# A change to a kernel

A Trainium2 kernel in raw Bass. Each change is traced through the code before it is run; then its result is given, and at the end why.

## The inputs

From the reference program:

~~~python
D_MODEL = 1024
BATCH = 1
SEQ = 512
DEPTH = 2
MEM_LEN = 256
D_FF = 2816
FFN_RES = 0.5
EPS = 1e-6
MIX_W = D_MODEL
CONV_W = D_MODEL // 4
CONV_LEN = 3
HG_HEAD_DIM = 64
HG_W = 3 * D_MODEL // 8
HG_HEADS = HG_W // HG_HEAD_DIM
HG_EXP_CLIP = 80.0
RW_HEAD_DIM = 64
RW_W = MIX_W - CONV_W - HG_W
RW_HEADS = RW_W // RW_HEAD_DIM
RW_DECAY_RANK = 64
RW_A_RANK = 64
RW_G_RANK = 128
RW_PROJ = 3 * RW_W + RW_DECAY_RANK + RW_A_RANK + RW_G_RANK
RW_SPLITS = (RW_W, 2 * RW_W, 3 * RW_W, 3 * RW_W + RW_DECAY_RANK, 3 * RW_W + RW_DECAY_RANK + RW_A_RANK)
RW_DECAY_SCALE = 0.606531
RW_GN_EPS = 64e-5
CONV_PROJ = 3 * CONV_W
HG_PROJ = 4 * HG_W
IN_W = CONV_PROJ + HG_PROJ + RW_PROJ
CHUNK = 64
XA_HEADS = 4
XA_HEAD_DIM = D_MODEL // XA_HEADS
DEPTH_2 = 1
A_HEADS = 4
A_QK_DIM = 64
A_V_DIM = 2 * A_QK_DIM
B_HEADS = 4
B_HEAD_DIM = 64
DILATED_PATTERNS = ((128, 1), (512, 4), (2048, 16))
DILATED_BLK = 128
C_HEADS = 4
C_HEAD_DIM = 64
IDX_HEADS = 8
IDX_DIM = 64
TOPK_MAX = 256
def setup_inputs(seed=0):
    out = dict(first_inputs(seed))
    for name, value in second_inputs(seed + 1).items():
        if name != "x":
            out[name + "_2"] = value
    return out
def setup_inputs(seed=0):
    import zlib
    import numpy as np
    out = dict(_drawn_inputs(seed))
    spreads = {}
    factors = {'conv_b': 3.071,
     'hgrn_lb_logits': 6.726,
     'hgrn_norm': 4.168,
     'rwkv_k_k': 6.96,
     'rwkv_ln_w': 4.694,
     'xattn_norm': 8.0,
     'mem_norm': 7.561,
     'ffn2_norm': 3.686,
     'lam_q1_2': 5.905,
     'lam_k1_2': 5.002,
     'norm_mem_2': 5.256,
     'norm_memkv_2': 3.691,
     'conv_b_2': 11.724,
     'lam_q2_2': 3.824,
     'lam_k2_2': 3.001}
    for name, (base, spread) in spreads.items():
        noise = np.random.default_rng([zlib.crc32(name.encode()), seed]).standard_normal(out[name].shape)
        drawn = base * np.exp(spread * noise) if base else spread * noise
        out[name] = jnp.asarray(drawn.astype(out[name].dtype))
    for name, factor in factors.items():
        out[name] = (out[name] * factor).astype(out[name].dtype)
    return out
~~~

## The kernel

This version passes the check below. Parts that the changes do not touch are left out, as marked.

~~~python
from contextlib import ExitStack, contextmanager
import math
import numpy as np
import concourse.bass as bass
from concourse import mybir
F32 = mybir.dt.float32
F32R = mybir.dt.float32r
I32 = mybir.dt.int32
ALU = mybir.AluOpType
ACT = mybir.ActivationFunctionType
AX = mybir.AxisListType
P = 128
D = 1024
S = 512
L = 2
MEM = 256
DFF = 2816
KD = D // P
KF = DFF // P
C = 64
NCH = S // C
# ... lines 22 to 26 left out
RING = 5
KEPT = 3
# ... lines 29 to 64 left out
    two = lambda m: np.concatenate([m, m], 0).astype(np.float32)
# ... lines 66 to 77 left out
def reach():
# ... lines 79 to 87 left out
    count = (dist <= 128).astype(int) + (dist % 4 == 0) + (dist % 16 == 0)
# ... lines 89 to 91 left out
def stage(nc, *signals):
    with ExitStack() as held:
        sems = [held.enter_context(nc.semaphore(name)) for name in signals]
        with nc.Block(no_gpsimd_drain=True) as block:
            yield (block, *sems)
        first, last = min(s.num for s in sems), max(s.num for s in sems)
        nc.all_engine_barrier(sems_to_clear=range(first, last + 1))
def chain(engine, sem):
    count = [0]
    def link(instruction):
        instruction.then_inc(sem, 1)
        count[0] += 1
        engine.wait_ge(sem, count[0])
# ... lines 105 to 107 left out
class Core:
    def __init__(self, nc, held):
        self.nc = nc
        at = (nc.sbuf_base + 31) // 32 * 32
# ... lines 112 to 116 left out
        self.xa = sb("xa_hi", [P, KD, S], at, F32R), sb("xa_lo", [P, KD, S], at + KD * kb2, F32R)
        self.spare = sb("spare", [P, 2 * KD * S], at)
# ... lines 119 to 126 left out
        self.ring, self.w_hi, self.w_lo = [], [], []
# ... lines 128 to 158 left out
        self.ps = held.enter_context(nc.psum_tensor("ps", [P, 8, 512], F32))
        self.loaded = [held.enter_context(nc.semaphore(f"loaded{j}")) for j in range(RING)]
        self.n_loaded = [0] * RING
# ... lines 162 to 168 stand in the diff
        at = self.layer * NV1 + VEC1[name][0] + k
        return self.vec1[:, at:at + 1]
# ... lines 171 to 174 left out
    def load_block(self, sp, j, block):
        rows, row, width = block
        sp.dma_start(self.ring[j][:, 0:width], rows[row]).then_inc(self.loaded[j], 16)
# ... lines 178 to 181 left out
def rms_norm(core, src, gain, n_tok=S, dst=None, parts=None):
# ... lines 183 to 186 left out
    with stage(nc, "squared", "summed", "rooted", "inverted", "scaled", "upper", "lower") as (
            block, squared, summed, rooted, inverted, scaled, upper, lower):
        @block.scalar
        def _(act):
            for k in range(KD):
                act.activation(sq[:, k * n_tok:(k + 1) * n_tok], src(k), ACT.Square).then_inc(squared, 1)
            act.wait_ge(summed, 1)
            act.activation(root, core.ps[:, 0, 0:n_tok], ACT.Sqrt, bias=core.eps(), scale=1.0 / D).then_inc(rooted, 1)
            if parts:
                for k in range(KD):
                    act.wait_ge(scaled, k + 1)
                    act.activation(parts[0][:, k, :], whole[:, k, :], ACT.Copy).then_inc(upper, 1)
        @block.tensor
        def _(pe):
            for k in range(KD):
                pe.wait_ge(squared, k + 1)
                last = pe.matmul(core.ps[:, 0, 0:n_tok], core.c("ones"), sq[:, k * n_tok:(k + 1) * n_tok],
                                 start=(k == 0), stop=(k == KD - 1))
            last.then_inc(summed, 1)
        @block.vector
        def _(dve):
            dve.wait_ge(rooted, 1)
            dve.reciprocal(root, root).then_inc(inverted, 1)
            dve.wait_ge(inverted, 1)
            for k in range(KD):
                to = whole[:, k, :] if parts else dst(k)
                dve.scalar_tensor_tensor(to, src(k), gain(k), root, ALU.mult, ALU.mult).then_inc(scaled, 1)
            if parts:
                for k in range(KD):
                    dve.wait_ge(upper, k + 1)
                    dve.tensor_tensor(parts[1][:, k, :], whole[:, k, :], parts[0][:, k, :].bitcast(F32),
                                      ALU.subtract).then_inc(lower, 1)
class Stream:
    def __init__(self, core, halved, parted, used):
# ... lines 221 to 226 stand in the diff
            last = {j: max((n for n, at in enumerate(self.slot) if at == j), default=j - RING) for j in range(part.slots)}
            j = min(last, key=last.get)
            self.before.append(last[j])
            self.slot.append(j)
            self.plan.append(block)
        return part
    def sync(self, sp, then=(), aside=None):
        core, total = self.core, len(self.plan)
        self.values += core.ahead
        for n in range(len(core.ahead), total):
            if aside is not None:
# ... lines 238 to 240 left out
            self.values.append(core.load_block(sp, self.slot[n], self.plan[n]))
        core.ahead = []
        for j, block in enumerate(then):
# ... lines 244 to 266 stand in the diff
            if ready is not None:
                ready(k)
            x_hi, x_lo = x(k)
            hi, lo = core.w_hi[j][:, k * P:(k + 1) * P], core.w_lo[j][:, k * P:(k + 1) * P]
# ... lines 271 to 298 left out
        self.core, self.sems = core, dict(zip(names, sems))
        self.stream = Stream(core, self["halved"], self["parted"], self["used"])
# ... lines 301 to 307 left out
class Norm:
    def __init__(self, phase, gain, parts, constants=None):
        self.phase, self.gain, self.parts, self.constants = phase, gain, parts, constants
# ... lines 311 to 314 left out
    def scalar(self, act, k):
        ph, core = self.phase, self.phase.core
# ... lines 317 to 319 left out
        act.activation(self.parts[0][:, k, :], core.resid[:, k, :], ACT.Copy, scale=self.gain(k)).then_inc(ph["upper"], 1)
    def vector(self, dve, k):
        ph, core = self.phase, self.phase.core
# ... lines 323 to 328 left out
        dve.wait_ge(ph["upper"], self.base + k + 1)
        dve.scalar_tensor_tensor(self.parts[1][:, k, :], core.resid[:, k, :], self.gain(k),
                                 self.parts[0][:, k, :].bitcast(F32), ALU.mult, ALU.subtract).then_inc(ph["lower"], 1)
    def tensor_sum(self, pe):
        ph, core = self.phase, self.phase.core
# ... lines 334 to 338 left out
        ph, core = self.phase, self.phase.core
# ... lines 340 to 342 left out
        ph, core = self.phase, self.phase.core
# ... lines 344 to 348 left out
class TwoNorms(Norm):
# ... lines 350 to 353 left out
        self.columns = phase.core.small[:, 104:108]
    def scalar(self, act, k):
        super().scalar(act, k)
        ph, core = self.phase, self.phase.core
# ... lines 358 to 361 left out
        ph, core = self.phase, self.phase.core
# ... lines 363 to 371 left out
        ph, core = self.phase, self.phase.core
# ... lines 373 to 375 left out
        ph, core = self.phase, self.phase.core
# ... lines 377 to 382 left out
        ph, core = self.phase, self.phase.core
# ... lines 384 to 386 left out
        ph, core = self.phase, self.phase.core
        act.wait_ge(ph["step"], 2)
        act.activation(core.total2, core.total2, ACT.Sqrt, bias=core.eps(),
                       scale=1.0 / D).then_inc(ph["rooted2"], 1)
    def scalar_columns(self, act):
        ph = self.phase
        act.wait_ge(ph["lined_up"], 1)
        act.activation(self.columns, ph.core.ps[:, 7, 0:4], ACT.Copy).then_inc(ph["columned"], 1)
    def vector_root(self, dve):
        ph, core = self.phase, self.phase.core
# ... lines 397 to 404 left out
        ph, core = self.phase, self.phase.core
# ... lines 406 to 411 left out
        core = self.phase.core
# ... lines 413 to 431 left out
    def __init__(self, phase, its_blocks, banks, norm=None):
        self.phase, self.core, self.blocks, self.banks, self.norm = phase, phase.core, its_blocks, banks, norm
# ... lines 434 to 462 left out
class Gated(Part):
# ... lines 464 to 471 left out
        ph = self.phase
# ... lines 473 to 481 left out
        ph, p = self.phase, self.base + i // 2
# ... lines 483 to 489 left out
    def rest(self, dve, p):
        ph, k = self.phase, p - self.base
        dve.wait_ge(ph["hid_upper"], p + 1)
        dve.tensor_tensor(self.core.hid_lo[:, k, :], self.prod[:, p % 2, :], self.core.hid_hi[:, k, :].bitcast(F32),
                          ALU.subtract).then_inc(ph["hidden"], 1)
    def vector(self, dve, i):
        ph, core, p = self.phase, self.core, self.base + i // 2
        self.done(dve, i)
        ps = core.ps[:, self.bank(i), :]
# ... lines 499 to 510 left out
class ConvGated(Part):
    def __init__(self, phase, its_blocks, norm, x, first_half):
# ... lines 513 to 519 left out
        spare = self.core.spare
# ... lines 521 to 526 left out
        ph = self.phase
# ... lines 528 to 534 left out
        ph, n = self.phase, self.base + i
# ... lines 536 to 550 left out
    def upper(self, act, p):
        ph = self.phase
        act.wait_ge(ph["whole"], p + 1)
        act.activation(self.core.hid_hi[:, p - self.base // 2, :], self.prod[:, p % 2, :],
                       ACT.Copy).then_inc(ph["hid_upper"], 1)
    def taps(self, dve, i):
        ph, n = self.phase, self.base + i
# ... lines 558 to 567 left out
    def rest(self, dve, p):
        ph, core, k = self.phase, self.core, p - self.base // 2
        dve.wait_ge(ph["hid_upper"], p + 1)
        dve.tensor_tensor(core.hid_lo[:, k, :], self.prod[:, p % 2, :], core.hid_hi[:, k, :].bitcast(F32),
                          ALU.subtract).then_inc(ph["hidden"], 1)
    def vector(self, dve, i):
        ph, core, n = self.phase, self.core, self.base + i
# ... lines 575 to 591 left out
    def __init__(self, phase, its_blocks, k_tiles, x, scale, then=None, banks=(4, 5, 6), source=None, first_banks=None):
# ... lines 593 to 596 left out
        ph = self.phase
# ... lines 598 to 612 left out
        ph, core = self.phase, self.core
# ... lines 614 to 621 left out
class Project(Part):
    def __init__(self, phase, its_blocks, banks, norm, x, dst, n_tok=S, source=None, first_banks=None, root=None, known=None):
        super().__init__(phase, its_blocks, banks, norm)
        self.x, self.dst, self.n_tok, self.source, self.first_banks = x, dst, n_tok, source, first_banks
        self.root, self.known, self.told = phase.core.root[:, :] if root is None else root, known, "projected"
        self.base = phase.take(self.told, self.n)
    def tensor_all(self, pe, aside=None):
        ph, ring = self.phase, len(self.banks)
        for i in range(self.n):
            if i >= ring:
                pe.wait_ge(ph[self.told], self.base + i - ring + 1)
# ... lines 633 to 645 left out
class Values(Part):
    def __init__(self, phase, its_blocks, x, tok_tiles, dst, bank_of, columns, columned, first_banks=None):
        super().__init__(phase, its_blocks, ())
        self.columns, self.columned = columns, columned
        self.x, self.tok_tiles, self.dst, self.bank_of, self.first_banks = x, tok_tiles, dst, bank_of, first_banks
        self.base = phase.take("copied", 2 * tok_tiles)
    def tensor_all(self, pe):
        ph, core = self.phase, self.core
        for n in range(self.n):
            g, b = divmod(n, 4)
# ... lines 656 to 662 stand in the diff
                    x_hi, x_lo = [x[:, 2 * b + k, t * P:(t + 1) * P] for x in self.x]
                    hi, lo = (a[slot][:, k * 512:(k + 1) * 512] for a in (core.w_hi, core.w_lo))
                    pe.matmul(out, x_hi, hi, start=(b + k == 0), stop=False)
# ... lines 666 to 681 left out
class MixIn(Project):
    slots, AHEAD, LORA = 3, 2, 3
    def __init__(self, phase, io, layer, norm, first_banks):
        core = phase.core
# ... lines 686 to 709 left out
        ph, core = self.phase, self.core
# ... lines 711 to 747 left out
    def scalar_aside(self, act, i, link):
        ph, core = self.phase, self.core
# ... lines 750 to 773 left out
        if i >= 18:
# ... lines 775 to 778 left out
            act.activation(self.z[n % 2][:, 1:S + 1], p, ACT.Copy, scale=self.vec("mu", ORDER[i] - RR)).then_inc(
# ... lines 780 to 804 left out
        ph, p = self.phase, self.core.big[:, ORDER[i], :]
# ... lines 806 to 812 left out
        ph, core, p = self.phase, self.core, self.core.big
# ... lines 814 to 843 left out
                dve.tensor_tensor_scan(three(self.b)[:, m], core.c("runs"), three(self.t2)[:, m], 0.0, ALU.mult,
                                       ALU.add).then_inc(ph["cum"], 1)
# ... lines 846 to 881 left out
class Recurrence:
    TURN_V, TURN_K, SCORES, UPDATES, INSIDE, ACROSS = 9, 10, 11, 12, 24, 25
    def __init__(self, phase, mix):
        core = phase.core
        self.phase, self.core, self.mix = phase, core, mix
# ... lines 887 to 893 left out
        self.att, self.kv, self.o = u[8], u[3].rearrange("p (f c) -> p f c", c=NCH), three(u[2])
        self.falls, self.state = u[0], u[7]
    def level(self, i):
        n, late = divmod(i - self.SCORES, 2)
        return (n, late) if 0 <= n <= len(LEVELS) else (None, None)
    def out_at(self, m, h, c):
        at = (4 * m + c // 2) % 8 * C
        return self.core.ps[half(h), 4 + c % 2 + m // 2 * 2, at:at + C]
    def tensor(self, pe, i):
        ph, ps = self.phase, self.core.ps
# ... lines 904 to 916 left out
        n, late = self.level(i)
# ... lines 918 to 944 left out
        if i == self.ACROSS:
            pe.wait_ge(ph["h_inside"], 1)
            state = self.state.rearrange("p (m e c) -> p m e c", m=3, c=NCH)
# ... lines 948 to 955 left out
    def scalar(self, act, i):
        ph, ps = self.phase, self.core.ps
# ... lines 958 to 965 left out
        n, late = self.level(i)
# ... lines 967 to 970 left out
        if i == self.ACROSS + 1:
            for m in range(3):
                act.wait_ge(ph["h_crossed"], 2 if m < 2 else 3)
                dst = self.o[:, m, :].rearrange("p (q r t) -> p r q t", r=2, t=C)
# ... lines 975 to 978 left out
        ph, size = self.phase, LEVELS[n]
# ... lines 980 to 987 left out
        ph = self.phase
# ... lines 989 to 994 left out
        ph, ps = self.phase, self.core.ps
# ... lines 996 to 1005 left out
        for bank in range(4):
# ... lines 1007 to 1010 left out
    def vector(self, dve, i, link):
        ph = self.phase
        n, late = self.level(i)
# ... lines 1014 to 1019 left out
        row = lambda a, m: a[:, m * S:(m + 1) * S]
# ... lines 1021 to 1031 left out
    def blank(self, pool):
        ph = self.phase
# ... lines 1034 to 1039 left out
        core, big = phase.core, phase.core.big
        self.phase, self.core, self.mix = phase, core, mix
# ... lines 1042 to 1053 left out
        ph, core, ps, mix = self.phase, self.core, self.core.ps, self.mix
# ... lines 1055 to 1097 left out
        ph = self.phase
# ... lines 1099 to 1113 left out
        ph, core, ps, mix = self.phase, self.core, self.core.ps, self.mix
# ... lines 1115 to 1148 left out
        ph = self.phase
# ... lines 1150 to 1152 left out
            dve.tensor_tensor_scan(self.m(self.cum, m), self.core.c("runs"), self.m(self.mix.log_w, m), 0.0, ALU.mult,
                                   ALU.add).then_inc(ph["p_cum"], 1)
    def vector(self, dve):
        ph, core, ps, mix = self.phase, self.core, self.core.ps, self.mix
# ... lines 1157 to 1191 left out
class Select:
    WEIGHTS, SCORES, PER_BLOCK = 6, 7, 4
# ... lines 1194 to 1197 left out
        core = phase.core
        self.phase, self.core = phase, core
        self.first, self.n_projected = first, n_projected
# ... lines 1201 to 1207 left out
        ph, d = self.phase, n - self.first
# ... lines 1209 to 1218 left out
        at = (i - self.SCORES) * self.PER_BLOCK
        return range(at, at + self.PER_BLOCK) if 0 <= at < self.n_parts else ()
    def tensor(self, pe, i):
        ph, core, ps = self.phase, self.core, self.core.ps
# ... lines 1223 to 1239 left out
        ph, ps = self.phase, self.core.ps
# ... lines 1241 to 1248 left out
        ph, core, n_rounds = self.phase, self.core, TOPK // 8
# ... lines 1250 to 1321 left out
        self.phase, self.core, self.dram, self.gain = phase, phase.core, dram, gain
# ... lines 1323 to 1326 left out
        self.row, self.columns = self.core.big[:, 18, 0:MEM], self.core.big[:, 18, MEM:MEM + 2]
# ... lines 1328 to 1333 left out
        ph = self.phase
# ... lines 1335 to 1341 left out
        ph, ps = self.phase, self.core.ps
# ... lines 1343 to 1365 left out
class Attend:
    def __init__(self, phase, q, mk, mv, parts, n_projected, n_copied):
        self.phase, self.core, self.q, self.mk, self.mv, self.parts = phase, phase.core, q, mk, mv, parts
# ... lines 1369 to 1379 left out
        ph, ps = self.phase, self.core.ps
# ... lines 1381 to 1392 left out
        ph, ps = self.phase, self.core.ps
# ... lines 1394 to 1401 left out
        ph, ps = self.phase, self.core.ps
# ... lines 1403 to 1439 left out
        ph, ps = self.phase, self.core.ps
# ... lines 1441 to 1453 left out
    def lower(self, dve, h, d):
        ph, n = self.phase, 2 * h + d
        dve.wait_ge(ph["o_upper"], n + 1)
        dve.tensor_tensor(self.parts[1][:, n, :], self.core.ps[:, self.gathered_bank(h, d), :],
                          self.parts[0][:, n, :].bitcast(F32), ALU.subtract).then_inc(ph["o_lower"], 1)
# ... lines 1459 to 1486 left out
    def take_turned(self, act, h, k):
        ph = self.phase
        act.wait_ge(ph["turned"], 2 * h + k + 1)
        act.activation(self.prob_t[:, h % 2, k, :], self.core.ps[:, self.turned_bank(h, k), :],
                       ACT.Copy).then_inc(ph["turned_out"], 1)
    def upper(self, act, h, d):
        ph, n = self.phase, 2 * h + d
        act.wait_ge(ph["gathered_o"], n + 1)
        act.activation(self.parts[0][:, n, :], self.core.ps[:, self.gathered_bank(h, d), :],
                       ACT.Copy).then_inc(ph["o_upper"], 1)
# ... lines 1497 to 1525 left out
class GroupNorm:
    EARLY, LATE = (0, 1, 2, 3, 4), (5, 6, 7)
# ... lines 1528 to 1566 left out
class HeadNorm:
    EARLY, LATE = (4, 5, 6, 7), (0, 1, 2, 3)
# ... lines 1569 to 1608 left out
                                     ALU.mult).then_inc(ph["y_normed"], 1)
class Mixed:
    BEGUN = 4
# ... lines 1612 to 1621 stand in the diff
        st, late = self.phase.stream, self.late
        self.upper(act, late.EARLY[0])
        st.split_hi(act, 0)
        for k in late.EARLY[1:]:
            self.upper(act, k)
        st.split_hi(act, 1)
        late.scalar_squares(act)
# ... lines 1629 to 1637 left out
    def vector_all(self, dve, memory):
        st, late = self.phase.stream, self.late
        self.lower(dve, late.EARLY[0])
        st.split_lo(dve, 0)
        for k in late.EARLY[1:]:
            self.lower(dve, k)
        late.vector_first(dve)
        for n in (1, 2):
            st.split_lo(dve, n)
        late.vector_invert(dve)
        st.split_lo(dve, 3)
        late.vector_last(dve)
# ... lines 1650 to 1656 stand in the diff
        for i in range(self.BEGUN):
            st.some(pe, out.first + i, late.EARLY, out.x, to(i), None if i else ready, closes=False)
            if i == 0:
                late.tensor_sums(pe)
            if i == 1:
                late.tensor_spread(pe)
        for i in range(self.BEGUN):
            st.some(pe, out.first + i, late.LATE, out.x, to(i), None if i else ready,
# ... lines 1665 to 1767 left out
def half(h):
    return slice(C * h, C * h + C)
# ... lines 1770 to 1801 left out
def take_updates(act, ps, kv, taken, base):
    dst = kv.rearrange("p f (b q r) -> p b q r f", b=2, r=2)
    for bank in range(4):
        r, b = divmod(bank, 2)
        act.activation(dst[:, b, :, r, :], ps[:, base + bank, 0:384].rearrange("p (q f) -> p q f", q=2),
                       ACT.Copy).then_inc(taken, 1)
# ... lines 1808 to 1810 left out
    return ps[half(r), 4 * r + 2 * h + n // 8, n % 8 * C:(n % 8 + 1) * C]
def rwkv(core):
# ... lines 1813 to 1819 stand in the diff
    dec = core.small[:, 32:56]
    chunks = lambda x: x.rearrange("p (m c t) -> p m c t", m=3, c=NCH)
# ... lines 1822 to 1831 left out
    with stage(nc, "made", "masked", "made_i", "inverse", "eyed", "blank", "made_x", "took_x",
# ... lines 1833 to 1859 left out
        def _(pe):
# ... lines 1861 to 1868 left out
            for q in range(NCH // 2):
# ... lines 1870 to 1874 left out
                last.then_inc(made, 1)
# ... lines 1876 to 1884 left out
            for n in range(n_merge):
                x, more, here, there = xs[n % 2], n < n_merge - 1, base(n), base(n + 1)
# ... lines 1887 to 1896 left out
                pe.wait_ge(blank, n + 1)
# ... lines 1898 to 1940 left out
        def _(act):
            act.activation(inv.rearrange("p (n t) -> p n t", t=C), core.c("eye").unsqueeze(1).to_broadcast([P, U3 // C, C]),
                           ACT.Copy).then_inc(eyed, 1)
            def clear(n):
                zeros = core.c("eye")[:, 0:1].unsqueeze(1).to_broadcast([P, U3 // 2 // sizes[n], sizes[n]])
                act.activation(columns(xs[n % 2], 1, sizes[n]), zeros, ACT.Copy, scale=0.0).then_inc(blank, 1)
            clear(0)
            clear(1)
            for n in range(n_merge):
                changed = (lambda t: columns(t, 1, sizes[n - 1])) if n else lambda t: t
                for g in range(2):
                    act.wait_ge(made_tt, 2 * n + g + 1)
                    act.activation(changed(turned_of(g)), changed(turned_in(base(n + 1), g)), ACT.Copy).then_inc(took_tt, 1)
                if n + 2 < n_merge:
                    act.wait_ge(made_v, 2 * (n + 1))
                    clear(n + 2)
            act.wait_ge(made_tt, 2 * n_merge + 2)
            act.activation(of_head(final_t, 1), row(base(n_merge) + 2, 0, 12), ACT.Copy).then_inc(took_tt, 1)
        @block.vector
        def _(dve):
# ... lines 1961 to 1967 left out
            for q in range(NCH // 2):
                dve.wait_ge(made, q + 1)
# ... lines 1970 to 1976 left out
            for n, size in enumerate(sizes):
                more, here, there = n < n_merge - 1, base(n), base(n + 1)
# ... lines 1979 to 1986 left out
                if more:
                    for g in range(2):
                        dve.wait_ge(made_v, 2 * n + g + 1)
                        to, more_of = cut(pairs(inv, g), 0, size), cut(two_banks(there, g), 0, size)
# ... lines 1991 to 1994 left out
                else:
                    dve.wait_ge(made_tt, 2 * n_merge + 2)
                    dve.tensor_copy(of_head(final_t, 0), row(there, 0, 12)).then_inc(took_tt, 1)
# ... lines 1998 to 2010 stand in the diff
        solved_of = lambda base, h: ps[:, base + 2 * h:base + 2 * h + 2, 0:384]
        of_head = lambda x, h: x[:, h * U3 // 2:(h + 1) * U3 // 2].rearrange("p (b t) -> p b t", b=2)
# ... lines 2013 to 2015 left out
        out_at = lambda m, h, c: ps[half(h), c % 2 + m // 2 * 2, (4 * m + c // 2) % 8 * C:((4 * m + c // 2) % 8 + 1) * C]
# ... lines 2017 to 2020 left out
        m3 = lambda x: x.rearrange("p (m e) -> p m e", m=3)
# ... lines 2022 to 2029 left out
        def _(pe):
# ... lines 2031 to 2036 left out
            pe.wait_ge(taken_s, 2)
# ... lines 2038 to 2044 left out
            last.then_inc(joined, 1)
            pe.wait_ge(taken_1, 2)
            solve(4, final_t, lambda m, h, c: att_of(q1, m, h, c), solved)
            pe.wait_ge(scaled_w, 4)
            for m, h, c in each():
                last = pe.matmul(out_at(m, h, c), att_of(from_state, m, h, c), att_of(rb, m, h, c), start=True, stop=True)
            last.then_inc(read_out, 1)
            pe.wait_ge(taken_v, 2)
# ... lines 2053 to 2058 left out
            last.then_inc(updated, 1)
            pe.wait_ge(grown_r, 3)
            for m, h, c in each():
                pe.matmul(out_at(m, h, c), token(v_n, m, h, c), att_of(rk, m, h, c), start=(m % 2 == 0 and c < 2),
                          stop=False)
            for m, h, c in each():
# ... lines 2065 to 2099 stand in the diff
                               ps[:, 4 + 2 * r + b, q0 * 192:(q0 + n) * 192].rearrange("p (q f) -> p q f", q=n),
                               ACT.Copy).then_inc(taken_kv, 1)
            act.wait_ge(out_0, 1)
            act.wait_ge(crossed, 1)
            for m in range(2):
# ... lines 2105 to 2110 stand in the diff
            dve.wait_ge(joined, 1)
            to = onto_state.rearrange("p (b q r) f -> p b q r f", b=2, r=2)
            for r, b, q0, n in ((1, 0, 0, 2), (0, 0, 1, 1), (0, 1, 0, 2), (1, 1, 0, 1)):
                before = 4 * b + 2 * q0 + r - 1
                dve.tensor_tensor(
                    to[:, b, q0:q0 + n, r, :].rearrange("p q (m e) -> p q m e", m=3),
                    ps[:, 2 * r + b, q0 * 192:(q0 + n) * 192].rearrange("p (q m e) -> p q m e", q=n, m=3),
                    dv[:, :, before:before + 2 * n - 1:2].rearrange("p m q -> p q m").unsqueeze(3).to_broadcast([P, n, 3, C]),
                    ALU.mult).then_inc(scaled_w, 1)
            dve.wait_ge(read_out, 1)
            for m in range(3):
                to = ar[:, 1, m].rearrange("p (q r) t -> p r q t", r=2)
                dve.tensor_tensor(to, to, tile_out(m), ALU.add).then_inc(grown_r, 1)
            dve.wait_ge(grown_r, 3)
# ... lines 2125 to 2139 stand in the diff
IK_BLOCK = VN
QT = S // P
def block2_attention(core):
# ... lines 2143 to 2160 left out
    with stage(nc, "scored", "topped", "exped", "inverted", "shared", "turned", "turned_out", "gathered",
# ... lines 2162 to 2165 left out
        def _(pe):
            def scores(n):
                h, i = units[n]
                q, k = tiles(h)
                if n >= 2:
                    pe.wait_ge(topped, 2 * (n - 1))
                for w in range(2):
                    pe.matmul(ps[:, 2 * (n % 2) + w, 0:(i + 1) * P], big[half(w), q, i * P:(i + 1) * P],
                              big[half(w), k, 0:(i + 1) * P], start=True, stop=True).then_inc(scored, 1)
            def turn(n):
                h, i = units[n]
                for t in range(n_turns[n], n_turns[n + 1]):
                    pe.wait_ge(shared, t + 1)
                    if t >= 2:
                        pe.wait_ge(turned_out, t - 1)
                    for k in range(i + 1):
                        last = pe.transpose(ps[:, 4 + t % 2, k * P:(k + 1) * P],
                                            probs[:, n % 4, t - n_turns[n], k * P:(k + 1) * P], core.c("ident"))
                    last.then_inc(turned, 1)
            def gather(n):
                h, i = units[n]
                pe.wait_ge(turned_out, n_turns[n + 1])
                if n >= 2:
                    pe.wait_ge(stored, n - 1)
                bank, t = 6 + n % 2, n_turns[n]
                for k in range(i + 1):
                    cols = slice(k * P, (k + 1) * P)
                    if apart[n]:
                        for w in range(2):
                            at = (2 * A_HEADS + h + w - 4) * C
                            last = pe.matmul(ps[half(w), bank, 0:P], v_n[:, k, at:at + C], turned_sb[:, (t + w) % 4, cols],
                                             start=(k == 0), stop=(k == i))
                    else:
                        last = pe.matmul(ps[:, bank, 0:P], v_n[:, k, h * P:(h + 1) * P], turned_sb[:, t % 4, cols],
                                         start=(k == 0), stop=(k == i))
                last.then_inc(gathered, 1)
            for n in range(3):
                scores(n)
            for n in range(len(units)):
                if n + 3 < len(units):
                    scores(n + 3)
                turn(n)
                if n:
                    gather(n - 1)
            gather(len(units) - 1)
        @block.vector
        def _(dve):
# ... lines 2213 to 2256 left out
        def _(act):
            def exps(n):
                h, i = units[n]
                width = (i + 1) * P
                for w in range(2):
                    act.wait_ge(topped, 2 * n + w + 1)
                    s = probs[:, n % 4, w, 0:width]
                    act.activation(s, s, ACT.Exp, scale=-1.0, bias=stats[:, n % 4, w, 0:1],
                                   accum_out=stats[:, n % 4, w, 1:2]).then_inc(exped, 1)
            def store(n):
                h, i = units[n]
                act.wait_ge(gathered, n + 1)
                to = h if h < 4 else 4 + (h - 4) // 2
                act.activation(out[:, to, i * P:(i + 1) * P], ps[:, 6 + n % 2, 0:P], ACT.Copy).then_inc(stored, 1)
            exps(0)
            exps(1)
            for n in range(len(units)):
                if n + 2 < len(units):
                    exps(n + 2)
                h, i = units[n]
                for t in range(n_turns[n], n_turns[n + 1]):
                    act.wait_ge(turned, t + 1)
                    act.activation(turned_sb[:, t % 4, 0:(i + 1) * P], ps[:, 4 + t % 2, 0:(i + 1) * P],
                                   ACT.Copy).then_inc(turned_out, 1)
                if n:
                    store(n - 1)
            store(len(units) - 1)
# ... lines 2284 to 2299 left out
class Setup:
# ... lines 2301 to 2386 left out
    def vector_rest(self, dve):
        ph, core, lam = self.phase, self.core, self.lam
        count = [L + 1]
# ... lines 2390 to 2430 left out
def begin(core, io):
    nc = core.nc
    names = Phase.SIGNALS + Phase.MIXERS + Setup.SIGNALS
    with stage(nc, *names) as (block, *sems):
# ... lines 2435 to 2440 left out
        def _(sp):
            def beside(sp, n):
                if n == RING:
                    setup.sync_rest(sp)
                if n == ffn.parts[1].first + KD:
                    setup.sync_bias(sp)
                mix.sync(sp, n)
            setup.sync(sp)
            phase.stream.sync(sp, blocks(io["mix_out"], 0, KD * P, KEPT), beside)
            sp.wait_ge(core.bias_kept, 16)
            sp.wait_ge(phase["lora"], 32)
            sp.dma_start(core.skewed.rearrange("p (h x) -> p h x", h=HEADS),
                         core.rows.unsqueeze(0).to_broadcast([P, HEADS, REACH])).then_inc(core.bias_kept, 16)
        @block.gpsimd
        def _(pool):
            mix.recurrence.blank(pool)
        @block.tensor
        def _(pe):
            ffn.parts[0].tensor_all(pe, setup.tensor)
            setup.tensor_ready(pe)
            for part in ffn.parts[1:]:
                part.tensor_all(pe)
            mix.tensor_all(pe)
        @block.scalar
        def _(act):
            first_scalar(act)
            act.wait_ge(phase["guarded"], 2)
            ffn.parts[0].scalar_all(act, setup.scalar)
            for part in ffn.parts[1:]:
                part.scalar_all(act)
            mix.scalar_all(act)
        @block.vector
        def _(dve):
            setup.vector_guards(dve)
            first_vector(dve)
            ffn.parts[0].vector_all(dve, setup.vector_steps)
            for part in ffn.parts[1:]:
                part.vector_all(dve)
            mix.vector_all(dve)
def between(core, io, layer):
# ... lines 2481 to 2483 left out
    with stage(nc, *names) as (block, *sems):
# ... lines 2485 to 2494 left out
        if last:
            then = blocks(io["w_out"], 0, KD * P, KEPT)
            n_mixed = phase.given["mixed"]
            order = [*range(IQ, IQ + 4), IK_BLOCK, IK_BLOCK + 1, *range(IQ)]
# ... lines 2499 to 2513 left out
        def _(sp):
            attention.sync(sp)
            phase.stream.sync(sp, then, select.sync if last else mix.sync)
            sp.wait_ge(phase["shifted" if last else "lora"], 16 * (HEADS // 2 if last else 2))
        if not last:
            @block.gpsimd
            def _(pool):
                mix.recurrence.blank(pool)
        @block.tensor
        def _(pe):
            attention.tensor_all(pe)
            ffn2.tensor_all(pe)
            if last:
                w_in.tensor_all(pe)
                values.tensor_all(pe)
            else:
                ffn1.tensor_all(pe)
                mix.tensor_all(pe)
        @block.scalar
        def _(act):
            attention.scalar_all(act)
            ffn2.scalar_all(act)
            if last:
                w_in.scalar_all(act)
                values.scalar_all(act)
            else:
                ffn1.scalar_all(act)
                mix.scalar_all(act)
        @block.vector
        def _(dve):
            attention.vector_all(dve)
            ffn2.vector_all(dve)
            if last:
                w_in.vector_all(dve)
                values.vector_all(dve, lambda dve, n: select.vector(dve, w_in.n + n))
            else:
                ffn1.vector_all(dve)
                mix.vector_all(dve)
def finish(core, io, out):
# ... lines 2553 to 2555 left out
    with stage(nc, *names, "ended", "stored") as (block, *sems, ended, stored):
# ... lines 2557 to 2564 left out
        def _(sp):
            attention.sync(sp)
            phase.stream.sync(sp)
            for k in range(KD):
                sp.wait_ge(ended, k + 1)
                sp.dma_start(out[:, k, :], core.resid[:, k, :]).then_inc(stored, 16)
            sp.wait_ge(stored, 16 * KD)
        @block.tensor
        def _(pe):
            attention.tensor_all(pe)
            ffn.tensor_all(pe)
            last.tensor_sum(pe)
        @block.scalar
        def _(act):
            attention.scalar_all(act)
            ffn.scalar_all(act)
            last.scalar_root(act)
        @block.vector
        def _(dve):
            attention.vector_all(dve)
            ffn.vector_all(dve)
            last.vector_root(dve)
            for k in range(KD):
                h = core.resid[:, k, :]
                dve.scalar_tensor_tensor(h, h, last.gain(k), core.root[:, :], ALU.mult, ALU.mult).then_inc(ended, 1)
# ... lines 2590 to 2654 left out
~~~

## The check

Each version is built for the chip and then run in the instruction-level simulator with its race detector on. The run must end, and the outputs must be finite and agree with the reference within bounds. A version can fail by a data race, a semaphore race, a deadlock, NaN or inf, wrong values, a read of memory that it has not written, or a refusal by the build. The simulator fills memory that was never written with NaN and refuses most reads of bytes that still belong to an earlier tile.

## Change 1, to the kernel above

~~~diff
--- before.py
+++ after.py
@@ -162,7 +162,7 @@
         self.rows = nc.dram_tensor("bias_rows", (HEADS, REACH), F32, kind="Internal").ap()
         self.skewed = nc.dram_tensor("skewed", (P, HEADS * REACH), F32, kind="Internal").ap()
         self.bias_kept = held.enter_context(nc.semaphore("bias_kept"))
-        self.ahead = []
+        self.ahead, self.made = [], 0
     def c(self, name):
         return self.const[:, CONST[name][0]:CONST[name][0] + CONST[name][1]]
     def v1(self, name, k):
@@ -221,6 +221,7 @@
         self.core, self.halved, self.parted, self.used = core, halved, parted, used
         self.plan, self.values = [], []
         self.slot, self.before = [], []
+        self.made, core.made = core.made, 0
     def add(self, part):
         part.first = len(self.plan)
         for block in part.blocks:
@@ -244,23 +245,26 @@
             sp.wait_ge(self.used, max(n for n in range(total) if self.slot[n] == j) + 1)
             core.ahead.append(core.load_block(sp, j, block))
     def split_hi(self, act, n):
-        if n >= len(self.plan):
+        if not self.made <= n < len(self.plan):
             return
         core, j, width = self.core, self.slot[n], self.plan[n][2]
         act.wait_ge(core.loaded[j], self.values[n])
         act.activation(core.w_hi[j][:, 0:width], core.ring[j][:, 0:width], ACT.Copy).then_inc(self.halved, 1)
     def split_lo(self, dve, n):
-        if n >= len(self.plan):
+        if not self.made <= n < len(self.plan):
             return
         core, j, width = self.core, self.slot[n], self.plan[n][2]
-        dve.wait_ge(self.halved, n + 1)
+        dve.wait_ge(self.halved, n + 1 - self.made)
         dve.tensor_tensor(core.w_lo[j][:, 0:width], core.ring[j][:, 0:width], core.w_hi[j][:, 0:width].bitcast(F32),
                           ALU.subtract).then_inc(self.parted, 1)
+    def wait_parted(self, pe, n):
+        if n >= self.made:
+            pe.wait_ge(self.parted, n + 1 - self.made)
     def multiply(self, pe, n, k_tiles, x, out, ready=None, aside=None):
         self.some(pe, n, range(k_tiles), x, out, ready, aside).then_inc(self.used, 1)
     def some(self, pe, n, tiles, x, out, ready=None, aside=None, opens=True, closes=True):
         core, j = self.core, self.slot[n]
-        pe.wait_ge(self.parted, n + 1)
+        self.wait_parted(pe, n)
         for k in tiles:
             if aside is not None:
                 aside(k)
@@ -656,7 +660,7 @@
             if b == 0 and self.first_banks is not None:
                 self.first_banks(pe, g)
             slot = self.phase.stream.slot[self.first + n]
-            pe.wait_ge(ph["parted"], self.first + n + 1)
+            self.phase.stream.wait_parted(pe, self.first + n)
             for t in range(self.tok_tiles):
                 out = core.ps[:, self.bank_of(g, t), :]
                 for k in range(2):
@@ -1612,10 +1616,16 @@
     def __init__(self, phase, late):
         self.phase, self.core, self.late = phase, phase.core, late
         self.order = late.EARLY + late.LATE
+        self.made = len(late.EARLY) if phase.stream.made else 0
+    def count(self, k):
+        return self.order.index(k) + 1 - self.made
     def upper(self, act, k):
-        act.activation(self.core.xa[0][:, k, :], self.core.y[:, k, :], ACT.Copy).then_inc(self.phase["y_upper"], 1)
+        if self.count(k) > 0:
+            act.activation(self.core.xa[0][:, k, :], self.core.y[:, k, :], ACT.Copy).then_inc(self.phase["y_upper"], 1)
     def lower(self, dve, k):
-        dve.wait_ge(self.phase["y_upper"], self.order.index(k) + 1)
+        if self.count(k) <= 0:
+            return
+        dve.wait_ge(self.phase["y_upper"], self.count(k))
         dve.tensor_tensor(self.core.xa[1][:, k, :], self.core.y[:, k, :], self.core.xa[0][:, k, :].bitcast(F32),
                           ALU.subtract).then_inc(self.phase["y_lower"], 1)
     def scalar_all(self, act, memory):
@@ -1650,7 +1660,10 @@
         for k in late.LATE:
             self.lower(dve, k)
     def ready(self, pe):
-        return lambda k: pe.wait_ge(self.phase["y_lower"], self.order.index(k) + 1)
+        def wait(k):
+            if self.count(k) > 0:
+                pe.wait_ge(self.phase["y_lower"], self.count(k))
+        return wait
     def tensor_all(self, pe, out, aside):
         st, late, ready = self.phase.stream, self.late, self.ready(pe)
         to = lambda i: self.core.ps[:, out.bank(i), :]
@@ -1813,7 +1826,6 @@
     nc, ps, big = core.nc, core.ps, core.big
     s = [core.scr[:, n, :] for n in range(9)]
     a = [flat(big[:, 3 * n:3 * n + 3, :]) for n in range(9)]
-    spare = core.spare
     three = lambda x: x.rearrange("p (m t) -> p m t", m=3)
     ar = flat(big[:, 6:12, :]).rearrange("p (w m c t) -> p w m c t", w=2, m=3, c=NCH)
     b_hat, k_hat = a[4], a[5]
@@ -1998,13 +2010,13 @@
                     with_k(2 * n - 1)
     q1, from_v, from_state, onto_state = a[6], a[7], n_t, inv.rearrange("p (c f) -> p c f", c=NCH)
     kv = a[8].rearrange("p (c f) -> p c f", c=NCH)
-    state = spare[:, 0:NCH * 384].rearrange("p (c m f) -> p c m f", c=NCH, m=3)
+    state = a[4].rearrange("p (c m f) -> p c m f", c=NCH, m=3)
     y = a[5]
     head = lambda m, h: slice((2 * m + h) * C, (2 * m + h + 1) * C)
-    with stage(nc, "blank", "started", "first_v", "solved", "joined", "read_out", "updated", "out_0", "taken_s", "taken_1",
+    with stage(nc, "upper", "halved", "parted", "started", "first_v", "solved", "joined", "read_out", "updated", "out_0", "taken_s", "taken_1",
                "taken_v", "scaled_w", "grown_r", "taken_kv", "state_0", "state_1", "step_0", "step_1", "crossed",
                "y_done") as (
-            block, blank, started, first_v, solved, joined, read_out, updated, out_0, taken_s, taken_1, taken_v, scaled_w,
+            block, upper, halved, parted, started, first_v, solved, joined, read_out, updated, out_0, taken_s, taken_1, taken_v, scaled_w,
             grown_r, taken_kv, state_0, state_1, step_0, step_1, crossed, y_done):
         solved_at = lambda base, m, h, c: ps[half(c % 2), base + 2 * h + c // 4,
                                              (c // 2 % 2 * 3 + m) * C:(c // 2 % 2 * 3 + m + 1) * C]
@@ -2065,35 +2077,42 @@
                 last = pe.matmul(out_at(m, h, c), att_of(from_v, m, h, c), att_of(rb, m, h, c), start=False, stop=False)
             last.then_inc(out_0, 1)
             pe.wait_ge(taken_kv, 4)
-            pe.wait_ge(blank, 1)
-            for c in range(1, NCH):
+            for c in range(1, NCH + 1):
                 for h, there, made in ((0, state_0, step_0), (1, state_1, step_1)):
-                    pe.wait_ge(there, c)
+                    if c < NCH:
+                        pe.wait_ge(there, c)
                     if c < NCH - 1:
                         for m in range(3):
                             last = pe.matmul(ps[half(h), 4 + h, m * C:(m + 1) * C], onto_state[half(h), c, m * C:(m + 1) * C],
-                                             state[half(h), c, m, h * C:(h + 1) * C], start=True, stop=True)
+                                             state[half(h), c, m], start=True, stop=True)
                         last.then_inc(made, 1)
                 if c == 1:
                     pe.wait_ge(grown_r, 4)
+                    pe.wait_ge(out_0, 1)
                 for m in range(3):
-                    at = (4 * m + c // 2) % 8 * C
-                    last = pe.matmul(ps[:, c % 2 + m // 2 * 2, at:at + C], state[:, c, m, :], ar[:, 1, m, c],
-                                     start=False, stop=(m >= 1 and c >= NCH - 2))
+                    for h in range(2):
+                        if 1 <= c - h < NCH:
+                            last = pe.matmul(out_at(m, h, c - h), state[half(h), c - h, m], ar[half(h), 1, m, c - h],
+                                             start=False, stop=(m >= 1 and c - h >= NCH - 2))
             last.then_inc(crossed, 1)
-        @block.gpsimd
-        def _(pool):
-            pool.memset(spare[:, 0:NCH * 384], 0.0).then_inc(blank, 1)
         @block.scalar
         def _(act):
+            def tile_upper(k):
+                act.activation(core.xa[0][:, k, :], core.y[:, k, :], ACT.Copy).then_inc(upper, 1)
+            def block_upper(n):
+                act.wait_ge(core.loaded[n], core.ahead[n])
+                act.activation(core.w_hi[n][:, 0:KD * P], core.ring[n][:, 0:KD * P], ACT.Copy).then_inc(halved, 1)
+            for k in GroupNorm.EARLY:
+                tile_upper(k)
+            block_upper(0)
             for dst, made, taken in ((q1, first_v, taken_1), (from_v, solved, taken_v)):
                 act.wait_ge(made, 1)
                 for h in range(2):
                     act.activation(of_head(dst, h), solved_of(4, h), ACT.Copy).then_inc(taken, 1)
+                block_upper(1 if dst is q1 else 2)
             act.wait_ge(updated, 1)
-            act.wait_ge(blank, 1)
             for h, there in ((0, state_0), (1, state_1)):
-                act.activation(state[half(h), 1, :, h * C:(h + 1) * C], m3(ps[half(h), 4, 0:192]), ACT.Copy).then_inc(there, 1)
+                act.activation(state[half(h), 1], m3(ps[half(h), 4, 0:192]), ACT.Copy).then_inc(there, 1)
             to = kv.rearrange("p (b q r) f -> p b q r f", b=2, r=2)
             for r, b, q0, n in ((1, 0, 0, 2), (0, 0, 1, 1), (0, 1, 0, 2), (1, 1, 0, 1)):
                 act.activation(to[:, b, q0:q0 + n, r, :],
@@ -2105,6 +2124,15 @@
                 act.activation(apart(three(y)[:, m]), tile_out(m), ACT.Copy).then_inc(y_done, 1)
         @block.vector
         def _(dve):
+            def tile_lower(k):
+                dve.wait_ge(upper, GroupNorm.EARLY.index(k) + 1)
+                dve.tensor_tensor(core.xa[1][:, k, :], core.y[:, k, :], core.xa[0][:, k, :].bitcast(F32), ALU.subtract)
+            def block_lower(n):
+                dve.wait_ge(halved, n + 1)
+                dve.tensor_tensor(core.w_lo[n][:, 0:KD * P], core.ring[n][:, 0:KD * P],
+                                  core.w_hi[n][:, 0:KD * P].bitcast(F32), ALU.subtract).then_inc(parted, 1)
+            for k in GroupNorm.EARLY:
+                tile_lower(k)
             dve.wait_ge(started, 1)
             for h in range(2):
                 dve.tensor_copy(of_head(from_state, h), solved_of(0, h)).then_inc(taken_s, 1)
@@ -2125,15 +2153,19 @@
             dve.tensor_tensor(ar[:, 1, :, 1:], ar[:, 1, :, 1:],
                               dv[:, :, 0:NCH - 1].unsqueeze(3).to_broadcast([P, 3, NCH - 1, C]),
                               ALU.mult).then_inc(grown_r, 1)
+            for n in range(KEPT):
+                block_lower(n)
             dve.wait_ge(taken_kv, 4)
             for c in range(1, NCH - 1):
                 for h, there, made in ((0, state_0, step_0), (1, state_1, step_1)):
                     dve.wait_ge(made, c)
-                    dve.tensor_tensor(state[half(h), c + 1, :, h * C:(h + 1) * C], m3(kv[half(h), c, :]),
+                    dve.tensor_tensor(state[half(h), c + 1], m3(kv[half(h), c, :]),
                                       m3(ps[half(h), 4 + h, 0:192]), ALU.add).then_inc(there, 1)
             dve.wait_ge(crossed, 1)
             dve.tensor_copy(apart(three(y)[:, 2]), tile_out(2)).then_inc(y_done, 1)
             dve.wait_ge(y_done, 3)
+            dve.wait_ge(parted, KEPT)
+    core.made = KEPT
 A_HEADS, B_HEADS, C_HEADS, IDX = 4, 4, 4, 8
 HEADS = A_HEADS + B_HEADS + C_HEADS
 AQ, AK, BQ, BK, CQ, CK, IQ, VN, IK = 0, 4, 8, 10, 12, 14, 16, 20, 28
~~~

### Trace

Step 1. The hunks, in order.
- `Core`: adds `core.made`, starting at 0.
- `Stream.__init__`: takes `core.made`, resets it to 0.
- `split_hi`, `split_lo`, `wait_parted`, `some`: skip blocks below `self.made` and shift the `halved`/`parted` counts.
- `Values.tensor_all`: uses `wait_parted`.
- `Mixed`: `made` is 5 or 0; `y_upper`/`y_lower` counts shifted.
- `rwkv`: `state` moves from `spare` (3072 columns) to `a[4]` (1536); semaphore `blank` leaves, `upper`, `halved`, `parted` arrive.
- PE: block-diagonal across matmuls become one per head, head 1 a chunk later, plus a wait on `out_0`.
- GpSimd memset removed.
- ACT and DVE: split five y tiles into `xa` and three ring blocks into `w_hi`/`w_lo`; a final `parted` wait; `core.made = KEPT`.

Step 2. Does `state` fit? NCH = 8, m = 3, so f = 1536/24 = 64. `state[half(h), 1]` is [64,3,64] and `m3(ps[half(h), 4, 0:192])` is [64,3,64]. The old layout kept 128 columns for off-diagonal zeros. A matmul now contracts only 64 partitions of one head, so no zeros are needed and the memset has no remaining reader. Both waits on `blank`, on PE and ACT, go with it.

Step 3. State handshake. ACT writes chunk 1 and raises `state_0`/`state_1` to 1. DVE trips c = 1..6 write chunks 2..7, giving 7.
PE, c = 1: waits 1, steps into banks 4 (head 0) and 5 (head 1), then across for head 0 chunk 1 only, since c-h = 0 fails `1 <= c - h`.
c = 4: waits 4, steps, then head 0 chunk 4 and head 1 chunk 3.
c = 7: waits 7, no step because 7 < 7 is false, head 0 chunk 7 and head 1 chunk 6.
c = 8: no wait, head 1 chunk 7 only; `last` is this matmul for m = 2.
Steps are made for c = 1..6, matching DVE's `wait_ge(made, c)`. A step rewrites its bank only after the corresponding state count, hence after DVE's read.

Step 4. Accumulation. The rk matmuls open both banks of each pair with `start=(m % 2 == 0 and c < 2)` for each h; the across matmuls use `start=False` on the same columns and quadrants. Head 0 covers chunks 1..7 and head 1 chunks 1..7, each once. Every product equals its part of the old block-diagonal one.

Step 5. Could row tiles collide? Head 0 uses rows 0-63 and outputs partitions 0-63; head 1 uses 64-127 for both. In one trip they target banks c%2 and (c-1)%2 (or 2 higher for m = 2), different banks. On the next trip head 0 enters the bank head 1 just left, and the state wait does not cover head 1's last write, because the step matmuls precede it. The quadrants differ, however: the Trainium skill's PSUM page measured the row-tile collision within one bank and quadrant. Earlier writes of other row tiles are finished by `pe.wait_ge(out_0, 1)`. `read_out` already issues the same half-by-half form for all h and c. No conflict is visible.

Step 6. Is `a[4]` free? It is `b_hat`, big rows 12..14. `ar` is rows 6..11, y is 15..17, q1 18..20, from_v 21..23, kv 24..26. First write is ACT after `updated`. PE afterwards still reads `v_n`, `rk`, `from_v`, `rb`, `ar`, `onto_state`. The places of `v_n`, `rb` and `rk` are in left-out lines, as is any later use of `b_hat`; nothing printed puts them in rows 12..14.

Step 7. The early tiles. ACT writes `xa[0][:, k]`, k = 0..4, with `upper` reaching 5; DVE waits k+1, then writes `xa[1]`. `state` no longer overlaps `xa`, which is the same memory as `spare`. `core.y` tiles 0..4 are the `EARLY` set, read by `Mixed` at the start of the following phase without any wait in `upper`; whether they are written before `rwkv` rests on that and on earlier stages left out.
`tile_lower` has no increment. Is its write published? DVE is strict FIFO, and later DVE instructions in that stage increment `parted`, waited at `dve.wait_ge(parted, KEPT)` before the stage barrier. It is covered.

Step 8. The blocks. `block_upper(n)` waits `core.loaded[n]` for `core.ahead[n]`. The `then` list gives KEPT = 3 blocks enumerated into slots 0, 1, 2, and the values stay in `core.ahead` until the next `sync`. In the next `Stream`, `last` starts at j-5, so plan entries 0, 1, 2 get slots 0, 1, 2 as well. Width KD*P = 1024 matches. Does scratch `s` overlay `w_hi[0..2]`? MixIn has `slots = 3`, so it keeps slots 0..2 in use beside the scratch; the allocation itself is left out.

Step 9. Deadlock on the new order? ACT: five uppers, block 0, `first_v`, block 1, `solved`, block 2, then `updated`. DVE: five lowers, then `started` and `taken_s`, which PE needs before `joined`. Lowers need only the five uppers. DVE's block lowers follow the fourth `grown_r` and need `halved` 3, reached before ACT waits on `updated`. PE's `updated` needs `taken_v`, made before block 2. No cycle. `dst is q1` compares the same object, so indices 1 and 2 are right.

Step 10. Counts in the next phase. made = 3: `split_lo` at n = 3 waits `halved` ≥ 1, and `split_hi` at 3 is the first to increment. `wait_parted` at 3 waits 1; below 3 there is no wait, the barrier having ordered those writes. `used` keeps its full count, since every block is still multiplied. `Mixed.count`: order index 5 gives 1, 6 gives 2, 7 gives 3; EARLY gives at most 0 and is skipped by `upper`, `lower` and `ready` alike. HeadNorm follows `block2_attention`, where `core.made` is 0, so nothing is skipped.

Step 11. Clears. The last values, `upper` 5, `halved` 3, `parted` 3, `out_0` 1, are all waited inside the stage. The stage clears its whole range after a barrier. Next-phase loads into slots 0..2 raise `loaded` only after that barrier. `GroupNorm`'s scratch is not printed.

Step 12. Nothing printed fails. The riskiest new access is `state` in `a[4]` while PE still reads token and score arrays; `act.wait_ge(updated, 1)` closes it for readers up to the update, and the remaining addresses are unseen. Next is the unsignalled `tile_lower`, closed by `dve.wait_ge(parted, KEPT)`. The forecast is a pass, with the residual risk a race or wrong values from an overlay in hidden lines.

Verdict before the run: it passes the check (chance of passing: 82 in 100).

### Result

The version passed the check. It also gave the right result on a Trainium2 chip.

## Why change 1 passed

A near version failed with a data race:

~~~text
PsumBankConflict: PSUM bank conflict (core 0): PE WRITE(ps) and the earlier PE WRITE(ps) both use PSUM bank 1, partitions 0-31, and nothing orders them: the earlier instruction is PE instruction #3940 and engine PE is only synchronized with PE instructions through #3861. PSUM collision: two Tensor Engine matmuls from different row tiles (stationary operands at SBUF partitions 64 and 0, tiling mode 64x64) write the same PSUM bank quadrant (partitions 0-63 and 0-63) without ordering. The PE array runs different row tiles of one tiling mode concurrently; on trn2 this is NRT error 1004 (PSUM_COLLISION) at 4 or more fp32 columns per matmul and silently wrong sums at 1-2 columns.
[cut]
~~~

From that version to this one:

~~~diff
--- before.py
+++ after.py
@@ -2089,4 +2089,5 @@
                 if c == 1:
                     pe.wait_ge(grown_r, 4)
+                    pe.wait_ge(out_0, 1)
                 for m in range(3):
                     for h in range(2):
~~~

The easiest place to break was the split of the across product. The old matmul used `state[:, c, m, :]`, all 128 rows. The new one uses `state[half(h), c - h, m]`, so head 0 is a row tile at partition 0 and head 1 one at partition 64, both accumulating through `out_at`. The earlier group, `att_of(from_v, m, h, c)` against `att_of(rb, m, h, c)`, writes the same outputs. `solved_at` lays solutions out by `half(c % 2)`, so an odd chunk's `from_v` likely sits at partition 64, although `att_of` is not printed.

In the near version the last of those writes could still run when head 0, chunk 1 wrote bank 1, partitions 0-63. The message gives that bank, those partitions and stationary operands at 64 and 0, so this is the likely pair. The lines that differ are one: `pe.wait_ge(out_0, 1)`. Its increment sits on the last `from_v` matmul, and the Trainium skill's TensorE page has matmuls complete in program order, so all earlier writes are finished.

`grown_r`, `taken_kv` and the first state counts depend only on `read_out` or `updated`, both earlier. The deciding rule, in the skill's PSUM page and the message, is that different row tiles of one tiling mode must not write one bank and quadrant at once. Inside the loop each head keeps its own rows and its own output quadrants.

The trace in hindsight. The forecast was right, and step 5 decided it: it asked about row tiles and closed the question with `pe.wait_ge(out_0, 1)`. One claim there is likely false: "`read_out` already issues the same half-by-half form". By `solved_at` the stationary rows of `from_state` follow chunk parity, `half(c % 2)`, while the new across rows follow the head; that mismatch is the hazard. Step 12 ranked `state` in `a[4]` as the riskiest access, but the near run shows the row-tile order was more fragile. The pass leaves no fault seen in the overlays that steps 6 and 8 left open on unprinted lines, or in the early-tile order that step 7 left to earlier stages. The recounted numbers hold: state counts 1 to 7, and big rows 12 to 14.

To carry over. When a full-height TensorE matmul is split into half-height row tiles, list the earlier matmuls of the same tiling mode that write the same PSUM bank and quadrant from other rows, and find a PE wait on their completion, or an explicit PE drain, before the first new write.
